# A change to a kernel

A Trainium2 kernel in raw Bass. Each change is traced through the code before it is run; then its result is given, and at the end why.

## The inputs

From the reference program:

~~~python
D_MODEL = 1024
BATCH = 1
SEQ = 512
DEPTH = 2
CHUNK = 64
Q_BLOCK = 128
EPS = 1e-6
SSD_HEAD_DIM = 64
SSD_WIDTH = D_MODEL // 2
SSD_HEADS = SSD_WIDTH // SSD_HEAD_DIM
SSD_GROUPS = 2
SSD_STATE = 64
CONV_WIDTH = 4
XBC_WIDTH = SSD_WIDTH + 2 * SSD_GROUPS * SSD_STATE
POOL_WINDOWS = (2, 4, 8, 16)
POOL_GROUPS = len(POOL_WINDOWS)
POOL_WIDTH = D_MODEL // 4
POOL_GROUP_DIM = POOL_WIDTH // POOL_GROUPS
SB_HEAD_DIM = 64
SB_WIDTH = D_MODEL // 4
SB_HEADS = SB_WIDTH // SB_HEAD_DIM
MIX_WIDTH = SSD_WIDTH + POOL_WIDTH + SB_WIDTH
IN_WIDTH = SSD_WIDTH + XBC_WIDTH + SSD_HEADS + POOL_WIDTH + 3 * SB_WIDTH
PEER_HEADS = 8
PEER_TOPK = 16
N_KEYS = 128
N_EXPERTS = N_KEYS * N_KEYS
PEER_QDIM = 256
PEER_HALF = PEER_QDIM // 2
PEER_BLOCK = 128
kernel_name = "hybrid_ssd_pool_stickbreak_peer"
_drawn_inputs = setup_inputs
def setup_inputs(seed: int = 0):
    key = jax.random.key(seed)
    ks = jax.random.split(key, 22)
    L, D = DEPTH, D_MODEL
    f32 = jnp.float32
    nrm = jax.random.normal
    dt0 = jnp.exp(jax.random.uniform(ks[9], (L, SSD_HEADS), f32,
                                     float(np.log(1e-3)), float(np.log(1e-1))))
    return {
        'x': nrm(ks[0], (BATCH, SEQ, D), f32),
        'c': nrm(ks[1], (BATCH, D), f32),
        'ada_w': nrm(ks[2], (L, D, 6 * D), f32) * (0.5 * D ** -0.5),
        'ada_b': nrm(ks[3], (L, 6 * D), f32) * 0.01,
        'mix_norm_g': 1.0 + 0.05 * nrm(ks[4], (L, D), f32),
        'ffn_norm_g': 1.0 + 0.05 * nrm(ks[5], (L, D), f32),
        'w_in': nrm(ks[6], (L, D, IN_WIDTH), f32) * D ** -0.5,
        'conv_w': nrm(ks[7], (L, CONV_WIDTH, XBC_WIDTH), f32) * CONV_WIDTH ** -0.5,
        'conv_b': nrm(ks[8], (L, XBC_WIDTH), f32) * 0.01,
        'dt_bias': dt0 + jnp.log(-jnp.expm1(-dt0)),
        'a_log': jnp.log(jax.random.uniform(ks[10], (L, SSD_HEADS), f32, 1.0, 16.0)),
        'd_skip': 1.0 + 0.05 * nrm(ks[11], (L, SSD_HEADS), f32),
        'ssd_norm_g': 1.0 + 0.05 * nrm(ks[12], (L, SSD_WIDTH), f32),
        'pool_w': nrm(ks[13], (L, POOL_GROUPS, POOL_GROUP_DIM, POOL_GROUP_DIM), f32) * POOL_GROUP_DIM ** -0.5,
        'pool_scale': 1.0 + 0.1 * nrm(ks[14], (L, POOL_WIDTH), f32),
        'w_out': nrm(ks[15], (L, MIX_WIDTH, D), f32) * MIX_WIDTH ** -0.5,
        'peer_wq': nrm(ks[16], (L, D, PEER_HEADS * PEER_QDIM), f32) * D ** -0.5,
        'peer_keys': nrm(ks[17], (L, PEER_HEADS, 2, N_KEYS, PEER_HALF), f32) * PEER_HALF ** -0.5,
        'peer_u': nrm(ks[18], (L, N_EXPERTS, D), f32) * D ** -0.5,
        'peer_v': nrm(ks[19], (L, N_EXPERTS, D), f32),
        'final_norm_g': 1.0 + 0.05 * nrm(ks[20], (D,), f32),
    }
def setup_inputs(seed=0):
    import zlib
    import numpy as np
    out = dict(_drawn_inputs(seed))
    spreads = {}
    factors = {'conv_b': 3.489}
    for name, (base, spread) in spreads.items():
        noise = np.random.default_rng([zlib.crc32(name.encode()), seed]).standard_normal(out[name].shape)
        drawn = base * np.exp(spread * noise) if base else spread * noise
        out[name] = jnp.asarray(drawn.astype(out[name].dtype))
    for name, factor in factors.items():
        out[name] = (out[name] * factor).astype(out[name].dtype)
    return out
~~~

## The kernel

This version passes the check below. Parts that the changes do not touch are left out, as marked.

~~~python
from contextlib import ExitStack, contextmanager
import concourse.bass as bass
from concourse import mybir
F32 = mybir.dt.float32
F32R = mybir.dt.float32r
U32 = mybir.dt.uint32
ALU = mybir.AluOpType
ACT = mybir.ActivationFunctionType
AX = mybir.AxisListType
P = 128
LAYERS = 2
D = 1024
KT = D // P
T = 512
NT = T // P
EPS = 1e-6
HEADS = 8
# ... lines 18 to 20 left out
N_IN = 18
DT_TILE = 8
LOOSE = XP0
N_OUT = KT
N_Q = 16
N_KEYS = 128
OUT0 = N_IN
WQ0 = OUT0 + N_OUT
U0 = WQ0 + N_Q
EV0 = U0 + N_KEYS
STREAM = EV0 + N_KEYS
TAKEN = EV0
# ... lines 33 to 43 stand in the diff
HK = PH * TOPK
assert HK == P
GROUP = 4
GROUPS = N_KEYS // GROUP
GCHUNK = 64
GCHUNKS = T // GCHUNK
QUAD = 4
QUADS = T // QUAD
# ... lines 52 to 72 left out
    def __init__(self, eng, sem, settled=None):
        self.eng, self.sem, self.settled, self.base, self.n = eng, sem, settled, 0, 0
    def settle(self):
        self.eng.sem_inc(self.settled, 1)
    def link(self, ins):
        ins.then_inc(self.sem, 1)
        self.n += 1
        self.eng.wait_ge(self.sem, self.base + self.n)
# ... lines 81 to 87 left out
def build(nc, xT, cT, final_g, adaw, wst, params, keysT, g_dram, a_dram, outT):
    ctx = ExitStack()
    with ctx:
        def sb(name, shape, dt=F32, where=ctx):
            return where.enter_context(nc.sbuf_tensor(name, shape, dt))
        def sem(name):
            return ctx.enter_context(nc.semaphore(name))
        ident = sb("ident", [P, P])
        tri_le = sb("tri_le", [P, P])
        tri_ge = sb("tri_ge", [P, P])
        tri_lt = sb("tri_lt", [P, P])
        ones = sb("ones", [P, P])
        iota = sb("iota", [P, P])
        inv_count = sb("inv_count", [P, 2, T])
        x = sb("x", [P, KT, T])
        cond = sb("cond", [P, KT])
# ... lines 104 to 109 stand in the diff
        w_raw = sb("w_raw", [P, 2, D])
        w_hi = [sb(f"w_hi{s}", [P, KT, P], F32R) for s in range(2)]
        w_lo = [sb(f"w_lo{s}", [P, KT, P], F32R) for s in range(2)]
        tiny = sb("tiny", [P, 16, 32])
        def pcol(name, n=None):
            a, w = PCOL[name]
            return par[:, a:a + w]
        mixer = ExitStack()
        pj = sb("pj", [P, N_IN, PJW], where=mixer)
        h32 = sb("h32", [P, KT, T], where=mixer)
        nrm = sb("nrm", [P, 4, T], where=mixer)
# ... lines 121 to 156 left out
        keys = sb("keys", [P, SEGS, N_KEYS], where=router)
        qT = sb("qT", [P, 2, T], where=router)
# ... lines 159 to 180 left out
        stage = [sb(f"stage{s}", [P, N_KEYS, GCHUNK], where=r3) for s in range(2)]
# ... lines 182 to 184 left out
        act_in = [sb(f"act_in{s}", [P, 2, 2, T], where=ex) for s in range(2)]
        coef = sb("coef", [P, 2, T], where=ex)
        c_hi = sb("c_hi", [P, GROUP, T], F32R, where=ex)
# ... lines 188 to 197 stand in the diff
        s_in = sem("inputs_in")
        s_cond = sem("cond_ready")
# ... lines 200 to 208 stand in the diff
        s_wl = sem("w_lo_ready")
        s_tile = sem("tile_done")
        s_taken = sem("tile_taken")
# ... lines 212 to 218 left out
        s_rhs = sem("rhs_ready")
# ... lines 220 to 229 left out
        s_acs = sem("decay_sums_done")
        s_acv = sem("decay_diffs_ready")
# ... lines 232 to 268 left out
        s_sc = sem("key_scores_done")
# ... lines 270 to 288 left out
        def _(sp):
            sp.dma_start(x[:, :, :], xT).then_inc(s_in, 16)
            sp.dma_start(cond[:, :], cT).then_inc(s_in, 16)
            sp.dma_start(fin_g[:, :], final_g).then_inc(s_in, 16)
            def load_w(l, n, s):
                sp.dma_start(w_raw[:, s, :], wst[l, n]).then_inc(s_raw[s], 16)
            def next_w(l, n, s):
                sp.wait_ge(s_wh, l * STREAM + n + 1)
                sp.wait_ge(s_wl, l * STREAM + n + 1)
                load_w(l, n + 2, s)
            def store_act(l, p, s):
                sp.wait_ge(s_taken, l * TAKEN + p * 2 + (U0 + 4))
                sp.dma_start(a_dram[p], act_out[:, s, :, :]).then_inc(s_ast[s], 16)
            def load_group(l, g, h, s):
                for q in range(2):
                    sp.wait_ge(s_ast[q], (l * GROUPS + g + 2) * 16)
                sp.dma_start(act_in[s][:, :, :, :], a_dram[bass.ds(g * 2, 2)].rearrange("q p b t -> p q b t")
                             ).then_inc(s_ain[s], 16)
# ... lines 307 to 321 stand in the diff
                load_w(l, 1, 1)
                with sp.Fori(0, OUT0 // 2) as i:
                    for s in range(2):
                        next_w(l, i * 2 + s, s)
                with sp.Fori(0, N_OUT // 2) as i:
                    for s in range(2):
                        next_w(l, i * 2 + OUT0 + s, s)
                sp.wait_ge(s_rhs, l * RHS_PARTS + KT + 1)
                sp.dma_start(keys[:, :, :], keysT[l]).then_inc(s_keys, 16)
                with sp.Fori(0, N_Q // 2) as i:
                    for s in range(2):
                        next_w(l, i * 2 + WQ0 + s, s)
                def groups(first, times):
                    with sp.Fori(first, first + times) as g:
# ... lines 336 to 340 left out
                next_w(l, U0 + 1, 1)
                groups(0, G_REST0 + 1)
                for s in range(2):
# ... lines 344 to 353 stand in the diff
                store_act(l, N_KEYS // 2 - 1, 1)
                with sp.Fori(0, GROUPS // 2 - 1) as h:
                    for s in range(2):
                        for j in range(GROUP):
# ... lines 358 to 365 stand in the diff
            sp.dma_start(outT, x[:, :, :]).then_inc(s_ret, 16)
            sp.wait_ge(s_ret, 16)
        @block.gpsimd
        def _(pool):
            pool.memset(ones[:, :], 1.0).then_inc(s_const, 1)
            pool.memset(ident[:, :], 0.0).then_inc(s_const, 1)
            pool.memset(tri_le[:, :], 1.0).then_inc(s_const, 1)
# ... lines 373 to 376 left out
            pool.iota(inv_count[:, :, :], pattern=[[0, 2], [1, T]], base=1, channel_multiplier=0,
                      allow_small_or_imprecise_dtypes=True).then_inc(s_const, 1)
            pool.wait_ge(s_const, 7)
            pool.affine_select(out=ident[:, :], in_=ident[:, :], compare_op=ALU.not_equal, fill=1.0,
                               base=0, pattern=[[-1, P]], channel_multiplier=1).then_inc(s_const, 1)
            pool.affine_select(out=tri_le[:, :], in_=tri_le[:, :], compare_op=ALU.is_ge, fill=0.0,
                               base=0, pattern=[[1, P]], channel_multiplier=-1).then_inc(s_const, 1)
            pool.affine_select(out=tri_ge[:, :], in_=tri_ge[:, :], compare_op=ALU.is_ge, fill=0.0,
# ... lines 385 to 390 stand in the diff
            def hi(l, half, s, n=None):
                act.wait_ge(s_raw[s], (l * (STREAM // 2) + half + 1) * 16)
                if n is not None:
                    act.wait_ge(s_tile, l * STREAM + n + 1)
                nc.scalar.activation(w_hi[s][:, :, :].rearrange("p a b -> p (a b)"), w_raw[:, s, :],
                                     ACT.Copy).then_inc(s_wh, 1)
            def norm_squares(k0, k1):
                nc.scalar.activation(h32[:, k0:k1, :], x[:, k0:k1, :], ACT.Square).then_inc(s_sq, 1)
            def root(sem_in, val, src, dst, sem_out):
                act.wait_ge(sem_in, val)
                nc.scalar.activation(dst, src, ACT.Sqrt).then_inc(sem_out, 1)
            def normed_hi(l, which):
                for k in range(KT):
# ... lines 404 to 418 stand in the diff
                    hi(l, half + 1, s, n)
                    nc.scalar.activation(pj[:, n, PAD:PJW], bank[s][:, :], fn).then_inc(s_taken, 1)
                with act.Fori(0, LOOSE // 2) as i:
                    for s in range(2):
                        in_tile(i, s, i * 2 + s)
                for n in range(LOOSE, N_IN):
                    in_tile(n // 2, n % 2, n, ACT.Silu if Z0 <= n < Z0 + 4 else ACT.Copy)
                    if LOOSE < n <= LOOSE + 6:
# ... lines 427 to 438 stand in the diff
                nc.scalar.activation(tiny[:, 13, :], tiny[:, 12, :], ACT.Exp).then_inc(s_dec, 1)
                for tt in range(NT):
                    for g in range(2):
                        act.wait_ge(s_seg, l * 8 + tt * 2 + g + 1)
                        nc.scalar.activation(seg[:, g, :], seg[:, g, :], ACT.Exp).then_inc(s_exp, 1)
                def att_logs(h):
# ... lines 445 to 449 left out
                    nc.scalar.activation(ez[:, :], ez[:, :], ACT.Ln, bias=ones[:, 0:1]).then_inc(s_lg, 1)
# ... lines 451 to 457 left out
                nc.scalar.activation(hH[:, 0:6, :], mixed[:, 0:6, :], ACT.Copy).then_inc(s_hh, 1)
# ... lines 459 to 464 left out
                nc.scalar.activation(hH[:, 6:8, :], mixed[:, 6:8, :], ACT.Copy).then_inc(s_hh, 1)
                for n in range(N_OUT):
                    hi(l, n // 2 + (OUT0 // 2 + 1), n % 2, OUT0 + n)
                    if n % 2 == 1:
                        act.wait_ge(s_rhs, l * RHS_PARTS + KT + 1)
                        if n >= 3:
                            act.wait_ge(s_taken, l * TAKEN + (OUT0 + n - 2 + 3))
# ... lines 472 to 484 stand in the diff
                        act.wait_ge(s_ast[j // 2], (l * GROUPS + g + 1) * 16)
                    nc.scalar.activation(act_out[:, j // 2, j % 2, :], bank[j % 2][:, :], ACT.Gelu).then_inc(s_taken, 1)
                with act.Fori(0, NT) as tt:
# ... lines 488 to 493 left out
                    nc.scalar.activation(idxT[:, :, bass.ds(tt * P, P)],
                                         bank[2][:, 0:3 * P].rearrange("p (a b) -> p a b", a=3),
                                         ACT.Copy).then_inc(s_idx, 1)
                def store_chunk(c2, s, first):
                    if not first:
                        act.wait_ge(s_gst[s], (l * (GCHUNKS // 2) + c2) * 16)
                    with act.Fori(0, G_CHUNK) as i:
                        for j in range(GROUP):
                            u_block(c2 * (2 * G_CHUNK) + i + (G_GATE0 + s * G_CHUNK), j)
                            for u in range(TILE_QUADS):
                                q = i * (GROUP * TILE_QUADS) + (j * TILE_QUADS + u)
                                act.wait_ge(s_gm, l * QUADS + c2 * (2 * GCHUNK // QUAD) + (s * (GCHUNK // QUAD) + 3) + q)
                                nc.scalar.activation(
                                    stage[s][:, :, bass.ds(q * QUAD, QUAD)].rearrange("p e t -> p t e"),
                                    bank[2 + u][:, :].rearrange("p (t e) -> p t e", t=QUAD),
                                    ACT.Copy).then_inc(s_gv, 1)
# ... lines 510 to 524 left out
            act.wait_ge(s_gate, LAYERS + 1)
# ... lines 526 to 529 left out
        def _(pe):
            mm = nc.tensor.matmul
            steps = Steps(pe, None, s_pset)
            def project(l, n, s, rhs=None):
                pe.wait_ge(s_wh, l * STREAM + n + 1)
                pe.wait_ge(s_wl, l * STREAM + n + 1)
                pe.wait_ge(s_taken, l * TAKEN + n + 1)
                for k in range(KT):
                    if rhs is not None:
                        pe.wait_ge(s_rhs, rhs + k + 1)
                    for a, b in ((w_hi, hH), (w_hi, hL), (w_lo, hH)):
                        last = mm(bank[s][:, :], a[s][:, k, :], b[:, k, :],
                                  start=(k == 0 and a is w_hi and b is hH),
                                  stop=(k == KT - 1 and a is w_lo))
                last.then_inc(s_tile, 1)
            def norm_sum(first):
                for k in range(KT):
                    if k % 2 == 0:
                        pe.wait_ge(s_sq, first + k // 2 + 1)
                    last = mm(bank[2][:, :], ones[:, :], h32[:, k, :], start=(k == 0), stop=(k == KT - 1))
                last.then_inc(s_ssum, 1)
            pe.sem_inc(s_taken, 2)
            pe.sem_inc(s_scv, 2)
            pe.sem_inc(s_sc, 2)
            pe.sem_inc(s_gv, 2)
            pe.sem_inc(s_gm, 2)
            pe.sem_inc(s_ast[0], 16)
# ... lines 557 to 578 stand in the diff
                    for k in range(KT):
# ... lines 580 to 591 stand in the diff
                    last = mm(bank[6 + j][:, :], pw[:, j, :], pooled[:, j, :], start=True, stop=True)
                last.then_inc(s_pm, 1)
                pe.wait_ge(s_xbc, l * 6 + 6)
                for tt in range(NT):
                    if tt >= 2:
                        pe.wait_ge(s_trv, l * 5 + tt - 1)
                    for j in range(4):
                        last = nc.tensor.transpose(bank[2 + tt % 2][:, j * P:(j + 1) * P],
                                                   xbc[:, j, tt * P:(tt + 1) * P], ident[:, :])
# ... lines 601 to 605 left out
                pe.wait_ge(s_taken, l * TAKEN + N_IN + 2)
# ... lines 607 to 612 left out
                pe.wait_ge(s_acv, l + 1)
# ... lines 614 to 664 left out
                cb = [(5, 0), (6, 0), (7, 0), (7, 256)]
# ... lines 666 to 699 left out
                for g in range(2):
                    for k in range(2):
                        last = mm(bank[g][:, :], ones[:, :], y_tok[:, 2 * g + k, :], start=(k == 0), stop=(k == 1))
# ... lines 703 to 707 left out
                        att_scores(h + 2)
                    if h >= 1:
                        att_out(h - 1)
# ... lines 711 to 719 stand in the diff
                    pe.wait_ge(s_taken, l * TAKEN + n + (WQ0 + 3))
# ... lines 721 to 737 stand in the diff
                    pe.wait_ge(s_rt, l * NT + tt + 1)
# ... lines 739 to 744 stand in the diff
                    for j in range(GROUP):
                        project(l, i * GROUP + (U0 + G_GATE0 * GROUP + j), j % 2)
                        for u in range(TILE_QUADS):
# ... lines 748 to 750 left out
                            for t in range(QUAD):
                                last = mm(bank[2 + u][:, t * P:(t + 1) * P], oneh[:, u, t, :], gateh[:, u, t, :],
                                          start=True, stop=True)
                            last.then_inc(s_gm, 1)
                with pe.Fori(G_REST0, GROUPS) as g:
                    for j in range(GROUP):
                        project(l, g * GROUP + (U0 + j), j % 2)
                def v_block(b, j, first=False, final=False):
                    pe.wait_ge(s_wh, l * STREAM + b + (EV0 + 1))
                    pe.wait_ge(s_wl, l * STREAM + b + (EV0 + 1))
                    pe.wait_ge(s_coef, l * N_KEYS + b + 1)
                    for k in range(KT):
                        for w, c in ((w_hi, c_hi), (w_hi, c_lo), (w_lo, c_hi)):
                            last = mm(bank[k][:, :], w[j % 2][:, k, :], c[:, j, :],
                                      start=(first and w is w_hi and c is c_hi), stop=(final and w is w_lo))
                        if final and k < KT - 1:
                            last.then_inc(s_out, 1)
# ... lines 768 to 773 stand in the diff
                    for j in range(GROUP):
                        v_block(g * GROUP + j, j)
                for j in range(GROUP):
                    v_block(N_KEYS - GROUP + j, j, final=(j == GROUP - 1))
            norm_sum(LAYERS * KT)
        @block.vector
        def _(dve):
# ... lines 781 to 783 left out
            def lo(l, half, s, n=None):
                if n is not None:
                    dve.wait_ge(s_tile, l * STREAM + n + 1)
                dve.wait_ge(s_wh, l * STREAM + half * 2 + (s + 1))
                v.tensor_tensor(w_lo[s][:, :, :].rearrange("p a b -> p (a b)"), w_raw[:, s, :],
                                w_hi[s][:, :, :].rearrange("p a b -> p (a b)").bitcast(F32),
                                ALU.subtract).then_inc(s_wl, 1)
            def inv_root(psum, count, sem_var, sem_root, root_val):
                v.tensor_scalar(nrm[:, 0, :], psum, 1.0 / count, EPS, ALU.mult, ALU.add).then_inc(sem_var, 1)
# ... lines 793 to 801 left out
            def modulated(l, which):
                for k in range(KT):
                    v.scalar_tensor_tensor(h32[:, k, :], x[:, k, :], gs[:, which, k:k + 1], nrm[:, 2, :],
                                           ALU.mult, ALU.mult).then_inc(s_nrm, 1)
                for k in range(KT):
                    dve.wait_ge(s_hh, l * HI_PARTS + (which * (KT + 2) + k + 1))
                    v.scalar_tensor_tensor(hL[:, k, :], h32[:, k, :], mod[:, 3 * which, k:k + 1],
                                           hH[:, k, :].bitcast(F32), ALU.add, ALU.subtract).then_inc(s_rhs, 1)
# ... lines 810 to 812 left out
            ins.then_inc(s_const, 1)
            dve.wait_ge(s_const, 12)
            v.reciprocal(inv_count[:, :, :], inv_count[:, :, :]).then_inc(s_const, 1)
# ... lines 816 to 848 stand in the diff
                for k in range(KT):
                    ins = v.tensor_scalar(h32[:, k, :], h32[:, k, :], mod[:, 0, k:k + 1], None, ALU.add)
                ins.then_inc(s_h32, 1)
                q = lambda n: tiny[:, n, :]
                def in_lo(half, s, n):
                    lo(l, half + 1, s, n)
                def conv(j):
                    dve.wait_ge(s_taken, l * TAKEN + (XS0 + j + 3))
                    src = lambda w: pj[:, XS0 + j, PAD - 3 + w:PJW - 3 + w]
                    link(v.tensor_scalar(xbc[:, j, :], src(0), cw[:, j, 0:1], pcol("conv_b")[:, j:j + 1],
                                         ALU.mult, ALU.add))
# ... lines 860 to 862 left out
                    v.scalar_tensor_tensor(xbc[:, j, :], src(3), cw[:, j, 3:4], xbc[:, j, :],
                                           ALU.mult, ALU.add).then_inc(s_conv, 1)
                def time_step():
# ... lines 866 to 869 left out
                    v.scalar_tensor_tensor(q(2), q(1), -1.0, q(1), ALU.mult, ALU.min).then_inc(s_dt1, 1)
                    dve.wait_ge(s_dt2, l + 1)
                    v.tensor_scalar(q(5), q(3), 1.0, None, ALU.add).then_inc(s_dt3, 1)
# ... lines 873 to 882 left out
                    v.scalar_tensor_tensor(q(7).rearrange("p (t h) -> p t h", t=NT),
                                           q(1).rearrange("p (t h) -> p t h", t=NT), -1.0, ea,
                                           ALU.mult, ALU.mult).then_inc(s_dta, 1)
                with dve.Fori(0, LOOSE // 2) as i:
                    for s in range(2):
                        in_lo(i, s, i * 2 + s)
                cw = pcol("conv_w").rearrange("p (j w) -> p j w", j=6)
                xp = pj[:, XP0:XP0 + 2, :]
                for n in range(LOOSE, N_IN):
                    in_lo(n // 2, n % 2, n)
# ... lines 893 to 902 stand in the diff
                        link(v.tensor_tensor(pool_a[:, :, 1:], xp[:, :, 1:], xp[:, :, :PJW - 1], ALU.add))
                        link(v.tensor_tensor(pool_b[:, :, 3:], pool_a[:, :, 3:], pool_a[:, :, 1:PJW - 2], ALU.add))
                    if n == LOOSE + 7:
                        for p0, j, src in ((0, 0, pool_a), (64, 0, pool_b)):
                            v.tensor_tensor(pooled[p0:p0 + 64, j, :], src[p0:p0 + 64, j, PAD:], inv_count[p0:p0 + 64, j, :], ALU.mult)
                        link(v.tensor_tensor(pool_c[:, 1, 7:], pool_b[:, 1, 7:], pool_b[:, 1, 3:PJW - 4], ALU.add))
                    if n == LOOSE + 8:
                        link(v.tensor_tensor(pool_a[:, 1, 15:], pool_c[:, 1, 15:], pool_c[:, 1, 7:PJW - 8], ALU.add))
                        for p0, j, src in ((0, 1, pool_c), (64, 1, pool_a)):
                            ins = v.tensor_tensor(pooled[p0:p0 + 64, j, :], src[p0:p0 + 64, j, PAD:], inv_count[p0:p0 + 64, j, :], ALU.mult)
                        link(ins)
# ... lines 914 to 922 stand in the diff
                ins.then_inc(s_pmv, 1)
                def by_head(n, tt):
                    return tiny[:, n, tt * HEADS:(tt + 1) * HEADS].unsqueeze(2).broadcast_to([P, HEADS, HD])
                def heads(ap):
                    return ap.rearrange("p (h c) -> p h c", c=HD)
                for tt in range(NT):
                    dve.wait_ge(s_tr, l * 5 + tt + 1)
                    v.tensor_tensor(heads(xdt[:, tt, :]), heads(bank[2 + tt % 2][:, :]), by_head(1, tt),
                                    ALU.mult).then_inc(s_trv, 1)
# ... lines 932 to 937 left out
                for g in range(2):
                    dve.wait_ge(s_cb, l * 2 + g + 1)
                    v.tensor_tensor(cbm[:, g, :, :], bank[5 + g][:, :].rearrange("p (t c) -> p t c", t=NT),
                                    tri_le[:, :].unsqueeze(1).broadcast_to([P, NT, P]), ALU.mult).then_inc(s_cbv, 1)
# ... lines 942 to 944 left out
                for tt in range(NT):
                    for g in range(2):
# ... lines 947 to 949 left out
                        sums = tiny[:, 8, tt * HEADS + 4 * g:tt * HEADS + 4 * g + 4].unsqueeze(2).broadcast_to([P, 4, P])
# ... lines 951 to 954 left out
                    if tt < NT - 1:
                        if tt >= 1:
                            dve.wait_ge(s_y, l * NT + tt)
                        v.tensor_tensor(heads(xdd[:, :]), heads(xdt[:, tt, :]), by_head(11, tt), ALU.mult).then_inc(s_xdd, 1)
                    for g in range(2):
# ... lines 960 to 962 left out
                        v.tensor_tensor(smat[:, g, :].rearrange("p (h c) -> p h c", h=4),
                                        seg[:, g, :].rearrange("p (h c) -> p h c", h=4),
                                        cbm[:, g, tt, :].unsqueeze(1).broadcast_to([P, 4, P]), ALU.mult).then_inc(s_sm, 1)
# ... lines 966 to 981 left out
                    else:
# ... lines 983 to 986 left out
                        v.tensor_tensor(y_tok[:, tt, :], y_tok[:, tt, :], bank[3][:, :], ALU.add).then_inc(s_yv, 1)
                dve.wait_ge(s_taken, l * TAKEN + N_IN + 2)
                for j in range(4):
# ... lines 990 to 992 left out
                    v.tensor_tensor(xbc[:, j, :], xbc[:, j, :], pj[:, Z0 + j, PAD:PJW], ALU.mult).then_inc(s_ygv, 1)
# ... lines 994 to 1048 left out
                v.tensor_tensor(hL[:, 6:8, :], mixed[:, 6:8, :], hH[:, 6:8, :].bitcast(F32),
                                ALU.subtract).then_inc(s_rhs, 1)
                with dve.Fori(0, N_OUT // 2) as i:
                    for s in range(2):
# ... lines 1053 to 1055 left out
                        v.scalar_tensor_tensor(xk, bank[s][:, :], mod[:, 2, bass.ds(k, 1)], xk,
                                               ALU.mult, ALU.add).then_inc(s_taken, 1)
# ... lines 1058 to 1060 left out
                def best_keys(n, s):
                    sc = lambda tt: bank[2 + s][:, tt * P:(tt + 1) * P]
                    dve.wait_ge(s_sc, l * N_Q + n + 3)
# ... lines 1064 to 1069 left out
                    dve.wait_ge(s_scv, l * N_Q + n + 3)
# ... lines 1071 to 1088 left out
                with dve.Fori(0, NT) as tt:
                    with steps.loop(tt, NT, 16):
# ... lines 1091 to 1111 left out
                        v.tensor_tensor(bestv[:, :, :], bestv[:, :, :],
                                        gsum[:, 0, :].unsqueeze(2).broadcast_to([P, PH, TOPK]),
                                        ALU.subtract).then_inc(s_shift, 1)
# ... lines 1115 to 1119 left out
                        for a in range(2):
                            pk = pick[:, :, :]
                            pk4 = pick[:, :, :].rearrange("p (h k) j -> p h k j", h=PH)
                            link(v.tensor_tensor(pk, posf[:, a, :].unsqueeze(2).broadcast_to([P, HK, TOPK]),
                                                 iota[:, 0:TOPK].unsqueeze(1).broadcast_to([P, HK, TOPK]), ALU.is_equal))
                            u_next(7 + 2 * a)
                            link(v.tensor_tensor(pk4, pk4, ti[:, :, a, :].unsqueeze(2).broadcast_to(full), ALU.mult))
# ... lines 1127 to 1129 left out
                        link(v.reduce_sum(gsum[:, 0, :], bestv[:, :, :], AX.X))
                        link(v.reciprocal(gsum[:, 1, :], gsum[:, 0, :]))
                        v.tensor_tensor(route[:, 2, :].rearrange("p (h k) -> p h k", h=PH), bestv[:, :, :],
                                        gsum[:, 1, :].unsqueeze(2).broadcast_to([P, PH, TOPK]),
# ... lines 1134 to 1139 stand in the diff
                            q = i * (GROUP * TILE_QUADS) + (j * TILE_QUADS + u)
                            dve.wait_ge(s_gm, l * QUADS + 1 + q)
                            for q_ in range(QUAD):
                                t = q * QUAD + q_
                                v.tensor_scalar(oneh[:, u, q_, :], iota[:, :], idxT[:, 0, bass.ds(t, 1)], None, ALU.is_equal)
                                ins = v.tensor_scalar(gateh[:, u, q_, :], iota[:, :], idxT[:, 1, bass.ds(t, 1)],
                                                      idxT[:, 2, bass.ds(t, 1)], ALU.is_equal, ALU.mult)
                            ins.then_inc(s_oh, 1)
                        u_lo(i + G_GATE0, j)
                with dve.Fori(G_REST0, GROUPS - 1) as g:
                    for j in range(GROUP):
                        u_lo(g, j)
                def coefs(h, s, j):
# ... lines 1153 to 1155 left out
                    link(v.tensor_tensor(coef[:, j % 2, :].rearrange("p (c t) -> p c t", c=GCHUNKS),
                                         act_in[s][:, j // 2, j % 2, :].rearrange("p (c t) -> p c t", c=GCHUNKS),
                                         gates[s][:, :, j, :], ALU.mult))
                    link(v.tensor_copy(c_hi[:, j, :], coef[:, j % 2, :]))
                    v.tensor_tensor(c_lo[:, j, :], coef[:, j % 2, :], c_hi[:, j, :].bitcast(F32),
                                    ALU.subtract).then_inc(s_coef, 1)
                for j in range(GROUP):
                    if j >= 2:
                        coefs(0, 0, j - 2)
# ... lines 1165 to 1173 stand in the diff
                            coefs(h, s, j + 2)
                        else:
                            coefs(h + s, 1 - s, j - 2)
                        b = h * (2 * GROUP) + (s * GROUP + j)
                        lo(l, h * GROUP + (EV0 // 2 + s * 2 + j // 2 + 1), j % 2, b + EV0)
                with dve.Fori(0, GROUPS // 2 - 1) as h:
# ... lines 1180 to 1191 left out
                v.memset(tiny[:, 15, 0:1], 0.0).then_inc(s_gate, 1)
# ... lines 1193 to 1198 left out
def kernel(**inputs):
# ... lines 1200 to 1203 left out
    L = LAYERS
    def cols(v, n=KT):
        return v.reshape(L, n, P).transpose(0, 2, 1)
    def tiles(w):
        return w.reshape(L, KT, P, -1, P).transpose(0, 3, 2, 1, 4)
# ... lines 1209 to 1211 left out
    w_cols = np.concatenate([w_in[:, :, z_end:dt0], w_in[:, :, dt0 + HEADS:xp_end], w_in[:, :, :z_end],
                             w_in[:, :, xp_end:]], axis=2)
    w_dt = w_in[:, :, dt0:dt0 + HEADS].reshape(L, KT, P, HEADS).transpose(0, 2, 1, 3).reshape(L, P, KT * HEADS)
    u = a["peer_u"].reshape(L, N_KEYS, N_KEYS, KT, P).transpose(0, 2, 4, 3, 1)
# ... lines 1216 to 1223 stand in the diff
        pw[:, j // 2, o:o + 64, o:o + 64] = a["pool_w"][:, j]
    wide = lambda v: np.broadcast_to(v[:, None, :], (L, P, HEADS))
    packed = {
        "ada_b": cols(a["ada_b"], 48), "g_mix": cols(a["mix_norm_g"]), "g_ffn": cols(a["ffn_norm_g"]),
        "conv_w": a["conv_w"].reshape(L, 4, 6, P).transpose(0, 3, 2, 1).reshape(L, P, 24),
        "conv_b": cols(a["conv_b"], 6), "ssd_g": cols(a["ssd_norm_g"], 4), "pool_scale": cols(a["pool_scale"], 2),
        "d_skip": cols(np.repeat(a["d_skip"], HD, axis=1), 4), "dt_bias": wide(a["dt_bias"]), "a_log": wide(a["a_log"]),
        "w_dt": w_dt, "pool_w": pw.transpose(0, 2, 1, 3).reshape(L, P, 2 * P),
# ... lines 1232 to 1250 left out
~~~

## The check

Each version is built for the chip and then run in the instruction-level simulator with its race detector on. The run must end, and the outputs must be finite and agree with the reference within bounds. A version can fail by a data race, a semaphore race, a deadlock, NaN or inf, wrong values, a read of memory that it has not written, or a refusal by the build. The simulator fills memory that was never written with NaN and refuses most reads of bytes that still belong to an earlier tile.

## Change 1, to the kernel above

~~~diff
--- before.py
+++ after.py
@@ -33,11 +33,12 @@
 assert EV0 % 2 == 0 and U0 % 2 == 0 and WQ0 % 2 == 0 and OUT0 % 2 == 0
 PAD = 16
 PJW = PAD + T
-ADA_W = 6 * D * KT // N_KEYS
-ADA_BLOCKS = 6 * D // ADA_W
-ADA_ROWS = KT // 2
-ADA_TERMS = ADA_BLOCKS * KT
-assert ADA_BLOCKS == N_KEYS // 8 and ADA_TERMS == N_KEYS
+ADA_SETS = 3
+ADA_COLS = 2 * D
+ADA_GROUPS = ADA_COLS // T
+ADA_SLOTS = 3
+ADA_CHUNKS = ADA_SETS * KT
+ADA_BANK = ((7, 6, 7), (5, 6, 7))
 SEGS = 16
 PH = 8
 TOPK = 16
@@ -104,6 +105,7 @@
         fin_g = sb("fin_g", [P, KT])
         par = sb("par", [P, NPAR])
         mod = sb("mod", [P, 6, KT])
+        mod_raw = sb("mod_raw", [P, 6 * KT])
         gs = sb("gs", [P, 2, KT])
         hH = sb("hH", [P, KT, T], F32R)
         hL = sb("hL", [P, KT, T], F32R)
@@ -188,10 +190,9 @@
         c_lo = sb("c_lo", [P, GROUP, T], F32R, where=ex)
         ex.close()
         late = ExitStack()
-        sb("late_pad", [P, 16 * 1024], where=late)
-        ada_buf = sb("ada_buf", [P, 4, ADA_ROWS, ADA_W], where=late)
-        sb("late_pad2", [P, 2 * 1024], where=late)
-        ada_acc = sb("ada_acc", [P, 6 * D], where=late)
+        sb("late_pad", [P, 24960], where=late)
+        ada_buf = sb("ada_buf", [P, ADA_SLOTS, ADA_COLS], where=late)
+        ada_row = sb("ada_row", [P, T], where=late)
         late.close()
         bank = [ctx.enter_context(nc.psum_tensor(f"bank{i}", [P, T], F32)) for i in range(8)]
         s_const = sem("const_ready")
@@ -200,9 +201,11 @@
         s_gate = sem("layer_may_start")
         s_par = sem("params_in")
         s_keys = sem("keys_in")
-        s_ada = [sem(f"ada_in{s}") for s in range(4)]
-        s_adat = sem("ada_terms_summed")
+        s_ada = [sem(f"ada_in{s}") for s in range(ADA_SLOTS)]
+        s_adat = sem("ada_chunks_multiplied")
+        s_arow = sem("ada_rows_taken")
         s_adam = sem("modulation_done")
+        s_modr = sem("next_modulation_taken")
         s_mod = sem("mod_ready")
         s_raw = [sem(f"w_raw_in{s}") for s in range(2)]
         s_wh = sem("w_hi_ready")
@@ -307,15 +310,7 @@
                 sp.dma_start(gates[s][:, :, :, :],
                              g_dram[:, :, bass.ds(g * GROUP, GROUP), :].rearrange("c p b t -> p c b t")
                              ).then_inc(s_gin[s], 16)
-            def load_ada(src, cb, half, slot):
-                sp.dma_start(ada_buf[:, slot, :, :], adaw[src, cb * 2 + half]).then_inc(s_ada[slot], 16)
-            for c in range(4):
-                load_ada(LAYERS - 1, c // 2, c % 2, c)
-            with sp.Fori(1, ADA_BLOCKS // 2) as i:
-                for c in range(4):
-                    sp.wait_ge(s_adat, i * (4 * ADA_ROWS) + (c - 3) * ADA_ROWS)
-                    load_ada(LAYERS - 1, i * 2 + c // 2, c % 2, c)
-            with sp.Fori(0, LAYERS) as l:
+            for l in range(LAYERS):
                 sp.wait_ge(s_gate, l + 1)
                 sp.dma_start(par[:, :], params[l]).then_inc(s_par, 16)
                 load_w(l, 0, 0)
@@ -344,10 +339,8 @@
                     sp.wait_ge(s_gst[s], (l * (GCHUNKS // 2) + GCHUNKS // 2) * 16)
                 load_group(l, 0, 0, 0)
                 groups(G_REST0 + 1, 1)
-                load_ada(l, 0, 0, 0)
                 load_group(l, 1, 0, 1)
                 groups(G_REST0 + 2, GROUPS - 1 - (G_REST0 + 2))
-                load_ada(l, 0, 1, 1)
                 for j in range(2):
                     next_w(l, (EV0 - 2) + j, j)
                 store_act(l, N_KEYS // 2 - 2, 0)
@@ -358,8 +351,6 @@
                             next_w(l, h * (2 * GROUP) + (EV0 + s * GROUP + j), j % 2)
                         sp.wait_ge(s_coef, l * N_KEYS + h * (2 * GROUP) + (s * GROUP + GROUP))
                         load_group(l, h * 2 + (2 + s), h + 1, s)
-                        sp.wait_ge(s_adat, (l + 1) * ADA_TERMS + h * KT + (s + 1) * ADA_ROWS)
-                        load_ada(l, h + 1, s, s)
                 for j in range(2 * GROUP - 2):
                     next_w(l, (STREAM - 2 * GROUP) + j, j % 2)
             sp.wait_ge(s_fin, 1)
@@ -385,6 +376,16 @@
                                base=0, pattern=[[-1, P]], channel_multiplier=1).then_inc(s_const, 1)
             pool.affine_select(out=tri_lt[:, :], in_=tri_lt[:, :], compare_op=ALU.is_gt, fill=0.0,
                                base=0, pattern=[[1, P]], channel_multiplier=-1).then_inc(s_const, 1)
+            def load_ada(l, c):
+                n = l * ADA_CHUNKS + c
+                if n >= ADA_SLOTS:
+                    pool.wait_ge(s_adat, n - ADA_SLOTS + 1)
+                pool.dma_start(ada_buf[:, n % ADA_SLOTS, :], adaw[l, c]).then_inc(s_ada[n % ADA_SLOTS], 16)
+            for c in range(ADA_CHUNKS):
+                load_ada(0, c)
+            pool.wait_ge(s_rhs, KT + 1)
+            for c in range(ADA_CHUNKS):
+                load_ada(1, c)
         @block.scalar
         def _(act):
             steps = Steps(act, s_act)
@@ -404,15 +405,23 @@
                     act.wait_ge(s_nrm, l * 2 * KT + (which * KT + k + 1))
                     nc.scalar.activation(hH[:, k, :], h32[:, k, :], ACT.Identity,
                                          bias=mod[:, 3 * which, k:k + 1]).then_inc(s_hh, 1)
+            def ada_rows(at, i):
+                n = at * ADA_SETS + i
+                act.wait_ge(s_adat, n * KT + KT)
+                if n >= 1:
+                    act.wait_ge(s_adam, n)
+                nc.scalar.activation(ada_row[:, :], bank[ADA_BANK[at][i]][:, :], ACT.Copy).then_inc(s_arow, 1)
             act.wait_ge(s_in, 48)
             nc.scalar.activation(tiny[:, 0, 0:KT], cond[:, :], ACT.Silu).then_inc(s_cond, 1)
-            with act.Fori(0, LAYERS) as l:
+            for l in range(LAYERS):
                 steps.base, steps.n = l * ACT_STEPS, 0
                 act.wait_ge(s_gate, l + 1)
                 for k in range(0, KT, 2):
                     norm_squares(k, k + 2)
                 hi(l, 0, 0)
                 hi(l, 0, 1)
+                if l == 0:
+                    ada_rows(0, 0)
                 root(s_var, l * 2 + 1, nrm[:, 0, :], nrm[:, 1, :], s_root)
                 normed_hi(l, 0)
                 def in_tile(half, s, n, fn=ACT.Copy):
@@ -427,12 +436,16 @@
                         j = n - LOOSE - 1
                         act.wait_ge(s_conv, l * 6 + j + 1)
                         nc.scalar.activation(xbc[:, j, :], xbc[:, j, :], ACT.Silu).then_inc(s_xbc, 1)
+                    if l == 0 and n == KT + 1:
+                        ada_rows(0, 1)
                     if n == DT_TILE + 1:
                         act.wait_ge(s_dt1, l + 1)
                         nc.scalar.activation(tiny[:, 3, :], tiny[:, 2, :], ACT.Exp)
                         nc.scalar.activation(tiny[:, 4, 0:HEADS], pcol("a_log"), ACT.Exp).then_inc(s_dt2, 1)
                         act.wait_ge(s_dt3, l + 1)
                         nc.scalar.activation(tiny[:, 6, :], tiny[:, 5, :], ACT.Ln).then_inc(s_dt4, 1)
+                if l == 0:
+                    ada_rows(0, 2)
                 act.wait_ge(s_acv, l + 1)
                 nc.scalar.activation(tiny[:, 9, :], tiny[:, 8, :], ACT.Exp)
                 nc.scalar.activation(tiny[:, 11, :], tiny[:, 10, :], ACT.Exp)
@@ -472,13 +485,19 @@
                             norm_squares(n - 3, n - 1)
                 act.wait_ge(s_taken, l * TAKEN + WQ0 + 2)
                 norm_squares(N_OUT - 2, N_OUT)
+                if l == 0:
+                    ada_rows(1, 0)
                 root(s_var, l * 2 + 2, nrm[:, 0, :], nrm[:, 1, :], s_root)
                 normed_hi(l, 1)
-                with act.Fori(0, N_Q // 2) as i:
-                    for s in range(2):
-                        hi(l, i + (WQ0 // 2 + 1), s, i * 2 + (WQ0 + s))
-                        act.wait_ge(s_sc, l * N_Q + i * 2 + s + 1)
-                        nc.scalar.activation(qT[:, s, :], bank[s][:, :], ACT.Copy).then_inc(s_taken, 1)
+                for n in range(N_Q):
+                    s = n % 2
+                    hi(l, n // 2 + (WQ0 // 2 + 1), s, n + WQ0)
+                    act.wait_ge(s_sc, l * N_Q + n + 1)
+                    nc.scalar.activation(qT[:, s, :], bank[s][:, :], ACT.Copy).then_inc(s_taken, 1)
+                    if l == 0 and n == N_Q // 2 + 1:
+                        ada_rows(1, 1)
+                if l == 0:
+                    ada_rows(1, 2)
                 def u_block(g, j):
                     hi(l, g * (GROUP // 2) + (U0 // 2 + j // 2 + 1), j % 2, g * GROUP + (U0 + j))
                     if j % 2 == 0:
@@ -557,22 +576,36 @@
             pe.sem_inc(s_ast[1], 16)
             pe.wait_ge(s_const, 11)
             pe.wait_ge(s_cond, 1)
-            with pe.Fori(0, LAYERS) as l:
-                def modulation(b, first, last_col):
-                    for c in range(first, last_col):
-                        ins = mm(bank[b][:, c:c + 1], ada_acc[:, c * P:(c + 1) * P], ones[:, 0:1], start=True, stop=True)
+            for l in range(LAYERS):
+                def ada_chunk(at, c):
+                    n = at * ADA_CHUNKS + c
+                    i, k = c // KT, c % KT
+                    pe.wait_ge(s_ada[n % ADA_SLOTS], (n // ADA_SLOTS + 1) * 16)
+                    for j in range(ADA_GROUPS):
+                        last = mm(bank[ADA_BANK[at][i]][32 * j:32 * j + 32, :],
+                                  tiny[:, 0, k:k + 1].broadcast_to([P, 32]),
+                                  ada_buf[:, n % ADA_SLOTS, j * T:(j + 1) * T], start=(k == 0), stop=(k == KT - 1))
+                    last.then_inc(s_adat, 1)
+                def modulation(at, i, b):
+                    pe.wait_ge(s_arow, at * ADA_SETS + i + 1)
+                    out = bank[b][:, i * 2 * KT:(i + 1) * 2 * KT].rearrange("p (j m) -> p m j", m=T // P)
+                    for m in range(T // P):
+                        ins = mm(out[:, m, :], ada_row[:, m * P:(m + 1) * P], ident[:, 0:P:P // ADA_GROUPS], start=True, stop=True)
                     ins.then_inc(s_adam, 1)
-                pe.wait_ge(s_adat, (l + 1) * ADA_TERMS)
                 pe.wait_ge(s_gate, l + 1)
-                modulation(3, 0, 2 * KT)
+                if l == 0:
+                    for c in range(KT // 2):
+                        ada_chunk(0, c)
                 norm_sum(l * KT)
-                modulation(5, 2 * KT, 4 * KT)
+                if l == 0:
+                    for c in range(KT // 2, KT):
+                        ada_chunk(0, c)
+                    modulation(0, 0, 3)
                 project(l, 0, 0, rhs=l * RHS_PARTS)
-                project(l, 1, 1)
-                with pe.Fori(1, DT_TILE // 2) as i:
-                    for s in range(2):
-                        project(l, i * 2 + s, s)
-                modulation(5, 4 * KT, 6 * KT)
+                for n in range(1, DT_TILE):
+                    project(l, n, n % 2)
+                    if l == 0:
+                        ada_chunk(0, KT + n - 1)
                 pe.wait_ge(s_h32, l + 1)
                 w_dt = pcol("w_dt").rearrange("p (k h) -> p k h", k=KT)
                 for tt in range(NT):
@@ -580,12 +613,18 @@
                         last = mm(bank[4][:, tt * HEADS:(tt + 1) * HEADS], h32[:, k, tt * P:(tt + 1) * P],
                                   w_dt[:, k, :], start=(k == 0), stop=(k == KT - 1))
                 last.then_inc(s_dtm, 1)
-                with pe.Fori(DT_TILE // 2, N_IN // 2) as i:
-                    for s in range(2):
-                        project(l, i * 2 + s, s)
+                for n in range(DT_TILE, N_IN):
+                    project(l, n, n % 2)
+                    if l == 0:
+                        if n <= 2 * KT:
+                            ada_chunk(0, KT + n - 1)
+                        if n == DT_TILE + 2:
+                            modulation(0, 1, 5)
+                if l == 0:
+                    modulation(0, 2, 5)
                 pe.wait_ge(s_dta, l + 1)
-                mm(bank[5][:, 0:32], tri_le[:, :], tiny[:, 7, :], start=True, stop=True)
-                mm(bank[5][:, 32:64], ones[:, :], tiny[:, 7, :], start=True, stop=True).then_inc(s_acs, 1)
+                mm(bank[5][:, 64:96], tri_le[:, :], tiny[:, 7, :], start=True, stop=True)
+                mm(bank[5][:, 96:128], ones[:, :], tiny[:, 7, :], start=True, stop=True).then_inc(s_acs, 1)
                 pe.wait_ge(s_pool, l + 1)
                 pw = pcol("pool_w").rearrange("p (j c) -> p j c", j=2)
                 for j in range(2):
@@ -711,9 +750,10 @@
                 att_out(SB_HEADS - 1)
                 pe.wait_ge(s_rhs, l * RHS_PARTS + KT + 1)
                 steps.settle()
-                with pe.Fori(0, N_OUT // 2) as i:
-                    for s in range(2):
-                        project(l, i * 2 + (OUT0 + s), s)
+                for n in range(N_OUT):
+                    project(l, OUT0 + n, n % 2)
+                    if l == 0:
+                        ada_chunk(1, n)
                 norm_sum(l * KT + KT // 2)
                 pe.wait_ge(s_keys, (l + 1) * 16)
                 def scores(n, s):
@@ -721,17 +761,21 @@
                     pe.wait_ge(s_scv, l * N_Q + n + 1)
                     for tt in range(NT):
                         last = mm(bank[2 + s][:, tt * P:(tt + 1) * P], qT[:, s, tt * P:(tt + 1) * P],
-                                  keys[:, bass.ds(n, 1), :].rearrange("p a b -> p (a b)"),
-                                  start=True, stop=True)
+                                  keys[:, n, :], start=True, stop=True)
                     last.then_inc(s_sc, 1)
                 project(l, WQ0, 0, rhs=l * RHS_PARTS + KT + 1)
-                with pe.Fori(0, N_Q // 2 - 1) as i:
-                    for s in range(2):
-                        project(l, i * 2 + (WQ0 + s + 1), 1 - s)
-                        scores(i * 2 + s, s)
-                project(l, WQ0 + N_Q - 1, 1)
-                scores(N_Q - 2, 0)
+                for n in range(N_Q - 1):
+                    project(l, WQ0 + n + 1, (n + 1) % 2)
+                    scores(n, n % 2)
+                    if l == 0:
+                        ada_chunk(1, KT + n)
+                        if n == 1:
+                            modulation(1, 0, 4)
+                if l == 0:
+                    ada_chunk(1, ADA_CHUNKS - 1)
                 scores(N_Q - 1, 1)
+                if l == 0:
+                    modulation(1, 1, 4)
                 with pe.Fori(0, NT) as tt:
                     for m in range(G_PICK * GROUP):
                         project(l, tt * (G_PICK * GROUP) + (U0 + m), m % 2)
@@ -739,6 +783,8 @@
                     for a in range(3):
                         last = nc.tensor.transpose(bank[2][:, a * P:(a + 1) * P], route[:, a, :], ident[:, :])
                     last.then_inc(s_rtt, 1)
+                if l == 0:
+                    modulation(1, 2, 4)
                 pe.wait_ge(s_idx, l * NT + NT)
                 steps.settle()
                 with pe.Fori(0, G_GATE) as i:
@@ -768,6 +814,8 @@
                     last.then_inc(s_tile, 1)
                 pe.wait_ge(s_taken, l * TAKEN + TAKEN + 2)
                 pe.wait_ge(s_gv, l * QUADS + QUADS + 2)
+                if l == 0:
+                    pe.wait_ge(s_modr, 1)
                 for j in range(GROUP):
                     v_block(j, j, first=(j == 0))
                 with pe.Fori(1, GROUPS - 1) as g:
@@ -816,33 +864,18 @@
             dve.wait_ge(s_const, 13)
             dve.wait_ge(s_in, 48)
             v.memset(tiny[:, 15, 0:1], 0.0).then_inc(s_gate, 1)
-            def ada_term(done, chunks_in, cb, k, slot):
-                q = k % ADA_ROWS
-                if q == 0:
-                    dve.wait_ge(s_ada[slot], chunks_in)
-                acc = ada_acc[:, bass.ds(cb * ADA_W, ADA_W)]
-                w, c = ada_buf[:, slot, q, :], tiny[:, 0, k:k + 1]
-                if k == 0:
-                    ins = v.tensor_scalar(acc, w, c, None, ALU.mult)
-                else:
-                    dve.wait_ge(s_adat, done)
-                    ins = v.scalar_tensor_tensor(acc, w, c, acc, ALU.mult, ALU.add)
-                ins.then_inc(s_adat, 1)
-            dve.wait_ge(s_cond, 1)
-            with dve.Fori(0, ADA_BLOCKS // 2) as i:
-                for b in range(2):
-                    for k in range(KT):
-                        ada_term(i * (2 * KT) + (b * KT + k), (i + 1) * 16, i * 2 + b, k, 2 * b + k // ADA_ROWS)
-            with dve.Fori(0, LAYERS) as l:
+            for l in range(LAYERS):
                 steps.base, steps.n = l * DVE_STEPS, 0
                 lo(l, 0, 0)
                 lo(l, 0, 1)
                 dve.wait_ge(s_par, (l + 1) * 16)
                 v.memset(pj[:, :, 0:PAD], 0.0)
                 normed(l, 0)
-                dve.wait_ge(s_adam, l * 3 + 1)
+                if l == 0:
+                    dve.wait_ge(s_adam, 1)
                 m1 = mod[:, 0:2, :].rearrange("p a b -> p (a b)")
-                link(v.tensor_tensor(m1, bank[3][:, 0:2 * KT], pcol("ada_b")[:, 0:2 * KT], ALU.add))
+                sums = bank[3] if l == 0 else mod_raw
+                link(v.tensor_tensor(m1, sums[:, 0:2 * KT], pcol("ada_b")[:, 0:2 * KT], ALU.add))
                 link(v.scalar_tensor_tensor(gs[:, 0, :], mod[:, 1, :], 1.0, pcol("g_mix"), ALU.add, ALU.mult))
                 modulated(l, 0)
                 dve.wait_ge(s_rhs, l * RHS_PARTS + KT)
@@ -893,10 +926,6 @@
                     if n < LOOSE + 6:
                         conv(n - LOOSE)
                     if n == DT_TILE:
-                        dve.wait_ge(s_adam, l * 3 + 3)
-                        m2 = mod[:, 2:6, :].rearrange("p a b -> p (a b)")
-                        link(v.tensor_tensor(m2, bank[5][:, 2 * KT:6 * KT], pcol("ada_b")[:, 2 * KT:6 * KT], ALU.add))
-                        link(v.scalar_tensor_tensor(gs[:, 1, :], mod[:, 4, :], 1.0, pcol("g_ffn"), ALU.add, ALU.mult))
                         time_step()
                     if n == LOOSE + 6:
                         dve.wait_ge(s_taken, l * TAKEN + (XP0 + 1 + 3))
@@ -914,9 +943,15 @@
                     if n == LOOSE + 9:
                         v.tensor_tensor(pooled[:, :, :], pooled[:, :, :], xp[:, :, PAD:], ALU.subtract).then_inc(s_pool, 1)
                 dve.wait_ge(s_acs, l + 1)
-                link(v.tensor_copy(q(8), bank[5][:, 0:32]))
-                v.tensor_copy(q(12), bank[5][:, 32:64])
-                v.tensor_tensor(q(10), bank[5][:, 32:64], q(8), ALU.subtract).then_inc(s_acv, 1)
+                if l == 0:
+                    dve.wait_ge(s_adam, ADA_SETS)
+                sums = bank[5] if l == 0 else mod_raw
+                m2 = mod[:, 2:6, :].rearrange("p a b -> p (a b)")
+                link(v.tensor_tensor(m2, sums[:, 2 * KT:6 * KT], pcol("ada_b")[:, 2 * KT:6 * KT], ALU.add))
+                link(v.scalar_tensor_tensor(gs[:, 1, :], mod[:, 4, :], 1.0, pcol("g_ffn"), ALU.add, ALU.mult))
+                link(v.tensor_copy(q(8), bank[5][:, 64:96]))
+                v.tensor_copy(q(12), bank[5][:, 96:128])
+                v.tensor_tensor(q(10), bank[5][:, 96:128], q(8), ALU.subtract).then_inc(s_acv, 1)
                 dve.wait_ge(s_pm, l + 1)
                 for j in range(2):
                     ins = v.tensor_scalar(mixed[:, 4 + j, :], bank[6 + j][:, :], pcol("pool_scale")[:, j:j + 1], None, ALU.mult)
@@ -1134,6 +1169,9 @@
                                         ALU.mult).then_inc(s_rt, 1)
                         u_next(11)
                         dve.wait_ge(s_idx, l * NT + tt + 1)
+                if l == 0:
+                    dve.wait_ge(s_adam, 2 * ADA_SETS)
+                    v.tensor_copy(mod_raw[:, :], bank[4][:, 0:6 * KT]).then_inc(s_modr, 1)
                 with dve.Fori(0, G_GATE) as i:
                     for j in range(GROUP):
                         for u in range(TILE_QUADS):
@@ -1165,9 +1203,6 @@
                     u_lo(GROUPS - 1, j)
                 def v_group(h, s, ahead=True):
                     for j in range(GROUP):
-                        term = s * ADA_ROWS + j
-                        ada_term(l * ADA_TERMS + h * KT + (ADA_TERMS + term),
-                                 (l * ADA_BLOCKS + h + (ADA_BLOCKS // 2 + 1)) * 16, h, term, s)
                         if j >= 2 and not ahead:
                             continue
                         if j < 2:
@@ -1216,8 +1251,7 @@
     ev = a["peer_v"].reshape(L, N_KEYS, N_KEYS, D).transpose(0, 2, 1, 3).reshape(L, N_KEYS, P, KT, P)
     stream = np.concatenate([tiles(w_cols), tiles(a["w_out"]), tiles(a["peer_wq"]), u, ev],
                             axis=1).reshape(L, STREAM, P, D)
-    ada = np.roll(a["ada_w"], -1, axis=0).reshape(L, 2, ADA_ROWS, P, ADA_BLOCKS, ADA_W).transpose(0, 4, 1, 3, 2, 5)
-    ada = ada.reshape(L, 2 * ADA_BLOCKS, P, ADA_ROWS, ADA_W)
+    ada = a["ada_w"].reshape(L, KT, P, ADA_SETS, ADA_COLS).transpose(0, 3, 1, 2, 4).reshape(L, ADA_CHUNKS, P, ADA_COLS)
     pw = np.zeros((L, 2, P, P), np.float32)
     for j in range(4):
         o = 64 * (j % 2)
~~~

### Trace

1. The diff in order.
- Constants: 3 sets × 8 k chunks, each 2048 columns; 3 slots; banks (7,6,7) and (5,6,7).
- SBUF: `mod_raw` is added; `late` becomes a pad of 24960 words, `ada_buf` [P,3,2048] and `ada_row` [P,512].
- Semaphores: `s_ada` goes from 4 to 3; `s_arow` and `s_modr` are new.
- SP: the ada loads and their `s_adat` waits go; the layer loop is unrolled.
- Pool: issues 48 chunk loads.
- ACT: `ada_rows` at six places; the N_Q loop is unrolled.
- PE: `ada_chunk`, a new `modulation`, several unrolled loops; decay sums move to bank 5 columns 64:128.
- DVE: `ada_term` goes, m2 moves behind `s_acs`, and a `mod_raw` copy is added.
- Host: `ada` is re-laid.

2. Does the space fit? Persistent bytes: six [P,128] tiles 3072, `inv_count` 4096, `x` 16384, `cond` and `fin_g` 64, `par` 1760 (the packed widths printed add up to 440), `mod` 192, `mod_raw` 192, `gs` 64, `hH` and `hL` 32768, `w_raw` 8192, `w_hi` 8192, `w_lo` 8192, `tiny` 2048. Sum 85216. Late: 99840 + 24576 + 2048 = 126464. Total 211680. The Trainium skill's SBUF page leaves about 208 KiB, so about 1,200 bytes remain.

3. Layout. ada column = i*2048 + j*512 + m*128 + p. The host reshape gives chunk i*8+k, rows k*128+p. The chunk matmul puts group j on partitions 32j..32j+31, all 32 equal. `modulation` multiplies `ada_row[:, m*P:(m+1)*P]` by `ident[:, 0:P:32]`, four columns picking partitions 0, 32, 64, 96. Output column is i*16 + j*4 + m, which is the 128-column tile index `ada_b` uses. Values agree.

4. Are the operands legal? Stationary is fp32 [128,32] with step 0, moving is [128,512], output starts at 0/32/64/96 and fills one bank. The Trainium skill's TensorE page admits those column tiles. `first_mm` clears a bank by quadrant, and each j has its own quadrant with `start` at k=0, so four open groups share bank 7 safely. Different column tiles may also use one bank at once.

5. Chunk ring. Load n waits `s_adat >= n-2`, so chunk n-3 has been multiplied. Load 3 waits 1; load 23 waits 21; load 47 waits 45. The reader waits `s_ada[n%3] >= (n//3+1)*16`: chunk 0 gives 16, chunk 15 gives 96 on slot 0, chunk 47 gives 256 on slot 2. One DMA per slot is in flight, so only its own 16 increments meet the wait.

6. Layer 0, set 0. PE runs chunks 0 to 3, `norm_sum` in bank 2, chunks 4 to 7. ACT has issued the squares and both `hi`, then waits `s_adat >= 8`; no cycle. PE waits `s_arow >= 1`, writes bank 3 columns 0:16, `s_adam` 1. DVE waits 1 and adds `ada_b`. Later transposes into bank 3 follow `s_xbc` 6, which depends on DVE's conv after that linked read.

7. Set 1. n=1..7 give chunks 8..14 in bank 6, n=8 gives chunk 15. ACT at n=9 waits `s_adat` 16 and `s_adam` 1. Could this block DVE's time step in a ring? DVE at n=8 has already run `in_lo(8)`, giving tile 10's low half, before it waits for ACT's `s_dt2`. ACT needs tile 9 and `s_conv` 3, whose `conv(2)` also precedes `time_step`. PE reaches chunk 15 and tile 9 without the later DVE work. `modulation(0,1,5)` at n=10 waits `s_arow` 2, which ACT posts before its dt work. It runs through.

8. Set 2. Chunks 16..23 run at n=9..16 in bank 7; its first reader was closed by `s_arow` 1. ACT after tile 17 waits `s_adat` 24 and `s_adam` 2, so `ada_row` is no longer being read. PE's third modulation waits `s_arow` 3, which also frees banks 6 and 7 before the pool matmuls overwrite them.

9. Bank 5. Modulation fills 16:48; decay sums use 64:128 and signal `s_acs`. DVE waits `s_acs` and `s_adam` 3, reads 16:48 and then 64:128, and posts `s_acv` last. Lines 607 to 612 are left out, but the passing DVE code also read bank 5 up to `s_acv`. Link count is unchanged: two links leave tile 8 and two appear here. m2 precedes the uses of `mod[:, 2]` and `gs[:, 1]`.

10. Layer 1's chunks, run in layer 0. Pool waits `s_rhs >= 9`, the point at which `mixed` is complete; PE waits the same before OUT tiles. OUT n=0..7 pair with chunks 24..31 in bank 5. ACT waits `s_adat` 32 and `s_adam` 3. `modulation(1,0,4)` comes after scores(1) and waits `s_arow` 4, already posted before `normed_hi`.

11. In the query loop, PE n=7 gives chunk 39. ACT at n=9 needs `s_adat` 40 and `s_adam` 4; its own `s_sc >= 10` means eight scores beyond the seed of 2, and PE does not need ACT's tile 9 copy to reach chunk 39. n=8..14 give chunks 40..46, then the extra call gives 47. `modulation(1,1,4)` waits `s_arow` 5; ACT's last row copy waits `s_adat` 48 and `s_adam` 5, after its tile 15 copy that scores(15) needs. No ring.

12. Bank 4. Scores use banks 2 and 3. The gate matmuls use `bank[2 + u]`; the seeds of 2 in `s_gm` and `s_gv` fit two quads in flight, so u is 0 or 1. Each modulation's `start=True` clears bits, not data, and each column gets a single matmul. DVE waits `s_adam` 6, copies 0:48, posts `s_modr`; PE waits it before `v_block` uses bank 4. Banks 5, 6, 7 were released by `s_arow` 4, 5, 6.

13. `mod_raw` at layer 1: DVE reads its own earlier write. PE waited `s_modr`, ran all `v_block`s, and DVE's x update waits on those, so completion is ordered. `tiny[:, 0]` had to survive to the end of layer 0 in the old version too, and does.

14. Removed waits. SP and DVE lose `s_ada`/`s_adat` waits that guarded only the old buffers. PE keeps `s_cond` 1 and `s_const` 11, covering `tiny` and `ident`. DVE's `s_cond` wait guarded only `ada_term`.

15. Overlay. `ada_buf` spans bytes 99840 to 124416 above the common base, `ada_row` up to 126464. Lines 121 to 156 and 159 to 184 hide the neighbours. Printed mixer heads (`pj` 38016, `h32` 16384, `nrm` 8192) end at 62592. Gate writes by DVE follow `s_adam` 6. Nothing printed overlaps at a live time; this stays unproved.

16. Weighing. Every wait has a reachable producer, bank reuse is closed by the waits traced above, and the index map is right. The riskiest new access is the DMA into `ada_buf` over mixer scratch, closed for layer 1 by `pool.wait_ge(s_rhs, KT + 1)`; for layer 0 it rests on the hidden layout, where a data race is the remaining risk. The forecast is a pass.

Verdict before the run: it passes the check (chance of passing: 75 in 100).

### Result

The version passed the check. It also gave the right result on a Trainium2 chip.

## Why change 1 passed

A near version failed with a data race:

~~~text
PsumBankConflict: PSUM bank conflict (core 0): PE WRITE(bank3) and the earlier PE WRITE(bank3) both use PSUM bank 3, partitions 0-31, and nothing orders them: the earlier instruction is PE instruction #44 and engine PE is only synchronized with PE instructions through #40. PSUM collision: two Tensor Engine matmuls from different row tiles (stationary operands at SBUF partitions 0 and 32, tiling mode 32x128) write the same PSUM bank quadrant (partitions 0-127 and 0-127) without ordering. The PE array runs different row tiles of one tiling mode concurrently; on trn2 this is NRT error 1004 (PSUM_COLLISION) at 4 or more fp32 columns per matmul and silently wrong sums at 1-2 columns.
[cut]
~~~

From that version to this one:

~~~diff
--- before.py
+++ after.py
@@ -589,8 +589,7 @@
                 def modulation(at, i, b):
                     pe.wait_ge(s_arow, at * ADA_SETS + i + 1)
-                    for c in range(2 * KT):
-                        j, m = c // 4, c % 4
-                        ins = mm(bank[b][:, i * 2 * KT + c:i * 2 * KT + c + 1], ada_row[32 * j:32 * j + 1, m * P:(m + 1) * P],
-                                 ones[32 * j:32 * j + 1, 0:1], start=True, stop=True)
+                    out = bank[b][:, i * 2 * KT:(i + 1) * 2 * KT].rearrange("p (j m) -> p m j", m=T // P)
+                    for m in range(T // P):
+                        ins = mm(out[:, m, :], ada_row[:, m * P:(m + 1) * P], ident[:, 0:P:P // ADA_GROUPS], start=True, stop=True)
                     ins.then_inc(s_adam, 1)
                 pe.wait_ge(s_gate, l + 1)
@@ -944,4 +943,5 @@
                     if n == LOOSE + 9:
                         v.tensor_tensor(pooled[:, :, :], pooled[:, :, :], xp[:, :, PAD:], ALU.subtract).then_inc(s_pool, 1)
+                dve.wait_ge(s_acs, l + 1)
                 if l == 0:
                     dve.wait_ge(s_adam, ADA_SETS)
@@ -950,5 +950,4 @@
                 link(v.tensor_tensor(m2, sums[:, 2 * KT:6 * KT], pcol("ada_b")[:, 2 * KT:6 * KT], ALU.add))
                 link(v.scalar_tensor_tensor(gs[:, 1, :], mod[:, 4, :], 1.0, pcol("g_ffn"), ALU.add, ALU.mult))
-                dve.wait_ge(s_acs, l + 1)
                 link(v.tensor_copy(q(8), bank[5][:, 64:96]))
                 v.tensor_copy(q(12), bank[5][:, 96:128])
~~~

The easiest place to break was `modulation`, which turns four row blocks of `ada_row` into columns of one PSUM bank. This version passes the whole `ada_row[:, m * P:(m + 1) * P]` as stationary operand, with `ident[:, 0:P:P // ADA_GROUPS]` selecting partitions 0, 32, 64 and 96. Every matmul contracts over all 128 partitions, so there is no second row tile.

The near version used `ada_row[32 * j:32 * j + 1, ...]`. At c = 4, j becomes 1 and the stationary operand starts at partition 32, while the same bank is still being written from partition 0. The message names exactly this: starts 0 and 32, both writing bank 3, with no ordering. The rule comes from the message, and the Trainium skill's PSUM page agrees: different row tiles may not write one bank at once, and queue order does not separate them.

The near version also read bank 5 for m2 after `s_adam` but before `s_acs`. PE could then be writing columns 64:128 of that bank. Here `dve.wait_ge(s_acs, l + 1)` stands before the first read. The printed message does not show that conflict, so it is likely but not run on its own.

The trace in hindsight. The forecast was right. Steps 3 and 9 hold the deciding facts. Step 3 describes the `ident` selection but only as an index map; step 4 tests column tiles of `ada_chunk`, and no step asks about row tiles in `modulation`. Step 9 names the decay sums and their `s_acs` signal, but does not say that the wait keeps the m2 read of columns 16:48 clear of that PE write to the same bank. Step 16 ranks the `ada_buf` overlay as riskiest instead.

Step 15 rested on left-out allocations, step 9 partly on left-out PE lines, and step 12 inferred the range of u from semaphore seeds because `TILE_QUADS` is not printed. The simulator pass settles the overlay and bank doubts for the checker, and the chip run gave the right result. Step 2's total recounts to 211680, leaving about 1,200 bytes.

To carry over. When small matmuls of one tiling mode write one PSUM bank quadrant from stationary slices at different 32-partition starts, check their row tiles for ordering; program order on PE does not supply it. When a PSUM read moves, check that it still follows the wait for every other engine's write to that bank, other columns included.
